# A change to a kernel

A Trainium2 kernel in raw Bass. Each change is traced through the code before it is run; then its result is given, and at the end why.

## The inputs

From the reference program:

~~~python
D_MODEL = 2048
BATCH = 1
SEQ = 256
DEPTH = 1
GRID_W = 64
CTX_LEN = 256
EPS = 1e-6
F32 = jnp.float32
SSD_D_INNER = 2048
SSD_HEADDIM = 64
SSD_HEADS = SSD_D_INNER // SSD_HEADDIM
SSD_GROUPS = 4
SSD_STATE = 128
SSD_CHUNK = 128
SSD_CONV = 5
SSD_GN = SSD_GROUPS * SSD_STATE
SSD_XBC = SSD_D_INNER + 2 * SSD_GN
HY_WIDTH = 2048
HY_ORDER = 2
HY_SHORT = 3
HY_EMB = 33
HY_BANDS = (HY_EMB - 1) // 2
HY_FILTER_HIDDEN = 64
HY_DECAY_TARGET = 1e-2
HY_FAST_DECAY_PCT = 0.3
HY_SLOW_DECAY_PCT = 1.5
N_BRANCH = 2
COL_Z = 0
COL_XBC = COL_Z + SSD_D_INNER
COL_DT = COL_XBC + SSD_XBC
COL_HY = COL_DT + 2 * SSD_HEADS
COL_GATE = COL_HY + (HY_ORDER + 1) * HY_WIDTH
IN_COLS = COL_GATE + N_BRANCH * D_MODEL
MOE_GROUPS = 4
MOE_PER_GROUP = 4
MOE_EXPERTS = MOE_GROUPS * MOE_PER_GROUP
MOE_HIDDEN = 512
MOE_TOPK = 2
kernel_name = 'hybrid_ssd_hyena_hmoe_dit_block'
~~~

The reference program's inputs, by name, type and shape:

~~~text
x: float32 [1, 256, 2048]
c: float32 [1, 2048]
ctx: float32 [1, 256, 2048]
c_ctx: float32 [2048]
ada_w: float32 [1, 2048, 12288]
ada_b: float32 [1, 12288]
norm1_g: float32 [1, 2048]
w_in: float32 [1, 2048, 15424]
ssd_conv_w: float32 [1, 5, 3072]
ssd_conv_b: float32 [1, 3072]
ssd_dt_bias: float32 [1, 2, 32]
ssd_a_log: float32 [1, 2, 32]
ssd_d: float32 [1, 32]
ssd_norm_g: float32 [1, 2048]
w_ssd_out: float32 [1, 2048, 2048]
hy_conv_w: float32 [1, 3, 6144]
hy_conv_b: float32 [1, 6144]
hy_f_w1: float32 [1, 33, 64]
hy_f_b1: float32 [1, 64]
hy_f_freq1: float32 [1, 64]
hy_f_w2: float32 [1, 64, 64]
hy_f_b2: float32 [1, 64]
hy_f_freq2: float32 [1, 64]
hy_f_w3: float32 [1, 64, 8192]
hy_bias: float32 [1, 2, 2048]
w_hy_out: float32 [1, 2048, 2048]
gate_b: float32 [1, 4096]
w_o: float32 [1, 2048, 2048]
norm2_g: float32 [1, 2048]
moe_w_rg: float32 [1, 2048, 4]
moe_b_rg: float32 [1, 4]
moe_w_re: float32 [1, 2048, 16]
moe_b_re: float32 [1, 16]
moe_w_gate: float32 [1, 16, 2048, 512]
moe_w_up: float32 [1, 16, 2048, 512]
moe_w_down: float32 [1, 16, 512, 2048]
final_g: float32 [2048]
~~~

## The kernel

This version passes the check below. Parts that the changes do not touch are left out, as marked.

~~~python
import math
from contextlib import ExitStack
import numpy as np
import concourse.bass as bass
from concourse import mybir
F32 = mybir.dt.float32
F32R = mybir.dt.float32r
ACT = mybir.ActivationFunctionType
ALU = mybir.AluOpType
AX_X = mybir.AxisListType.X
ds = bass.ds
P = 128
D = 2048
L = 256
KT = D // P
TT = L // P
GRID_W = 64
ROWS = L // GRID_W
EPS = 1e-6
HEADS, HDIM, GROUPS, STATE, CONV = 32, 64, 4, 128, 5
GH = HEADS // GROUPS
GC = GH * HDIM
# ... lines 23 to 25 left out
COL_DT = COL_XBC + XBC
COL_HY = COL_DT + 2 * HEADS
HY_SHORT = 3
COL_GATE = COL_HY + 3 * D
FILT, EMB = 64, 33
EXPERTS, PER, HID = 16, 4, 512
MG = EXPERTS // PER
SUB = 1024
RAW, HL = 8, 4
# ... lines 35 to 42 left out
VEC_AT, _n = {}, 0
for _name, _rows in VEC_ROWS:
    VEC_AT[_name] = _n
# ... lines 46 to 68 left out
    at = L / 2 - 0.5 - n
# ... lines 70 to 83 left out
        self.sem, self.base, self.i, self.per, self.local = sem, 0, None, 0, 0
    def inc(self, ins):
        ins.then_inc(self.sem, 1)
        self.local += 1
        return self.at()
    def at(self, back=0):
        n = self.base + self.local - back
        return n if self.i is None else self.i * self.per + n
    def own(self, eng, ins):
        eng.wait_ge(self.sem, self.inc(ins))
    def enter(self, i, per, start=0):
        self.base, self.local, self.i, self.per = self.base + self.local - start * per, 0, i, per
    def leave(self, end):
        assert self.local == self.per, (self.local, self.per)
        self.base, self.local, self.i = self.base + end * self.per, 0, None
class Box:
    pass
# ... lines 101 to 104 left out
        self.k, self.done = k, 0
        self.full = [sem(f"raw_full{s}") for s in range(RAW)]
        self.slots_free = sem("slots_free")
        self.w_used, self.hi_ready, self.lo_ready = sem("w_used"), sem("hi_ready"), sem("lo_ready")
        self.base = 0
    def slot(self, j, a):
        return self.k.raw[:, j % RAW, :].rearrange("p (a n) -> p a n", a=a)
    def hi(self, j, a):
        return self.k.w_hi[:, j % HL, :].rearrange("p (a n) -> p a n", a=a)
    def lo(self, j, a):
        return self.k.w_lo[:, j % HL, :].rearrange("p (a n) -> p a n", a=a)
# ... lines 116 to 120 left out
        base = self.base if used is self.lo_ready else 0
# ... lines 122 to 137 left out
    def split_hi(self, act, i, per, j):
        self.wait_full(act, i, per, j)
        act.wait_ge(self.w_used, i * per + (j + 1 + self.base))
        act.activation(self.k.w_hi[:, j % HL, :], self.k.raw[:, j % RAW, :], ACT.Copy).then_inc(self.hi_ready, 1)
    def split_lo(self, dve, i, per, j):
        dve.wait_ge(self.hi_ready, i * per + (j + 1 + self.base))
        dve.tensor_tensor(self.k.w_lo[:, j % HL, :], self.k.raw[:, j % RAW, :],
                          self.k.w_hi[:, j % HL, :].bitcast(F32), ALU.subtract).then_inc(self.lo_ready, 1)
def mm3(pe, out, lhs, rhs, start, stop):
    pe.matmul(out, lhs[0], rhs[0], start=start, stop=False)
    pe.matmul(out, lhs[0], rhs[1], start=False, stop=False)
    return pe.matmul(out, lhs[1], rhs[0], start=False, stop=stop)
def build(nc, io, consts):
    ctx = ExitStack()
    with ctx:
# ... lines 153 to 155 left out
        def place(name, shape, dt=F32, at=None):
            size = -(-4 * int(np.prod(shape[1:])) // 32) * 32
            where = addr[0] if at is None else at
            t = nc.alloc_sbuf_tensor_at(name, list(shape), dt, offset=where)
            assert where + size <= end, (name, where + size - end)
            if at is None:
                addr[0] += size
            k.where[name] = (where, where + size)
            return t
# ... lines 165 to 168 left out
        def sems(phase, *names):
            return [sem(f"{phase}_{n}") for n in names]
        k.where = {}
        k.pool_turn = sem("pool_turn")
        k.own = Steps(sem("dve_own"))
        k.psum = [ctx.enter_context(nc.psum_tensor(f"bank{b}", [P, 512], F32)) for b in range(8)]
# ... lines 175 to 177 left out
        k.h_hi = place("h_hi", [P, 2, KT, L], F32R)
        k.h_lo = place("h_lo", [P, 2, KT, L], F32R)
        k.tri = place("tri", [P, 6, P])
        k.ident, k.upper, k.lower, k.below, k.above, k.ones = (k.tri[:, n, :] for n in range(6))
        k.vcol = place("vcol", [P, VEC_SLOTS * P])
# ... lines 183 to 187 left out
        st = Stream(k, sem)
        def vec(name, tile, of=None):
            c = VEC_AT[name] + tile
            return k.vcol[:, c:c + 1] if of is None else k.vcol[of, c:c + 1]
        ada_w = wview(io["ada_w"][0])
        w_in = wview(io["w_in"][0])
# ... lines 194 to 210 left out
        def z_src(i, j):
            return row_src(w_in, 0, GC, i, j)
# ... lines 213 to 221 left out
        full = place("p1_full", [P, 4, 512], at=k.where["p1_toks"][0])
# ... lines 223 to 225 left out
        (s.in_rows, s.in_c, s.in_tok, s.in_small, s.colT, s.cols, s.cact, s.raw_used, s.mrow, s.mT, s.mod, s.act, s.h1mm, s.h1arg, s.hm, s.tokT, s.xt, s.fulls, s.hi, s.lo, s.norm) = sems(
            "p1", "in_rows", "in_c", "in_tok", "in_small", "colT", "cols", "cact", "raw_used", "mrow", "mT", "mod", "act",
            "h1mm", "h1arg", "hm", "tokT", "xt", "fulls", "hi", "lo", "norm")
# ... lines 229 to 422 left out
            def _(sp):
                sp.dma_start(wdt[:], w_in[:, :, COL_DT:COL_HY]).then_inc(s.wdt, 16)
                st.feed(sp, 6, 8, xbc_src, st.lo_ready, lambda j: ada_src(2, j))
                sp.wait_ge(s.wdt, 16)
            @block.gpsimd
            def _(pool):
                pool.memset(pad[:], 0.0).then_inc(s.zeroed, 1)
# ... lines 430 to 447 left out
                def turn(i, p):
                    pe.wait_ge(s.silud, i * 4 + 2 * p + 4)
                    pe.wait_ge(s.tok_copied, i * 4 + 2 * p + 2)
                    for c in range(2):
                        for t in range(4):
                            tr = pe.transpose(k.psum[4 + 2 * p + c][:, t * P:(t + 1) * P],
                                              k.xbc_act[:, 2 * p + c, t * P:(t + 1) * P], k.ident)
                        tr.then_inc(s.turned, 1)
# ... lines 456 to 567 left out
        ch, cl = k.where["h_hi"][0] + 4 * KT * L, k.where["h_lo"][0] + 4 * KT * L
# ... lines 569 to 592 left out
        brow = place("p3_brow", [P, 512], at=after("p3_arow"))
# ... lines 594 to 603 left out
        with nc.Block() as block:
            @block.sync
            def _(sp):
                sp.dma_start(bc[:, 0:2, :], io["ssd_dt_bias"].rearrange("a b h -> a (b h)")[0]
                             .partition_broadcast(P).rearrange("p (b h) -> p b h", b=2)).then_inc(s.bc, 16)
                sp.dma_start(bc[:, 2:4, :], io["ssd_a_log"].rearrange("a b h -> a (b h)")[0]
                             .partition_broadcast(P).rearrange("p (b h) -> p b h", b=2)).then_inc(s.bc, 16)
                sp.dma_start(bc[:, 4, :], io["ssd_d"][0].partition_broadcast(P)).then_inc(s.bc, 16)
                st.feed(sp, GROUPS, 32, lambda i, j: ada_src(i + 2, j), s.ada_used, lambda j: z_src(0, j))
# ... lines 613 to 770 left out
            def _(dve):
# ... lines 772 to 814 left out
                with dve.Fori(0, GROUPS) as g:
# ... lines 816 to 887 left out
                    dve.sem_inc(s.ydone, 1)
                    own.leave(GROUPS)
        st.done += 128
        k.ys_hi = place("ys_hi", [P, KT, L], F32R, at=free)
        k.ys_lo = place("ys_lo", [P, KT, L], F32R, at=after("ys_hi"))
        low = after("ys_lo")
        gz = place("p4_gz", [P, TT, GC], at=low)
# ... lines 895 to 905 stand in the diff
                    return w_in[:, 4 * j:4 * j + 4, ds(i * 256 + COL_GATE + half * D, 256)]
# ... lines 907 to 1030 stand in the diff
            s = Box()
            s.gated, s.merged = sems(
                f"p{phase}", "gated", "merged")
            with nc.Block() as block:
                @block.sync
                def _(sp):
                    st.feed(sp, 8, 8, src, st.lo_ready, following)
                @block.tensor
                def _(pe):
                    with pe.Fori(0, 8) as i:
                        for j in range(8):
# ... lines 1042 to 1046 left out
                            for c in range(2):
                                for kk in range(4):
# ... lines 1049 to 1051 left out
                                    cols = slice(c * P, (c + 1) * P)
# ... lines 1053 to 1057 left out
                def _(act):
                    act.sem_inc(s.gated, 1)
                    with act.Fori(0, 8) as i:
                        for j in range(8):
                            st.split_hi(act, i, 8, j)
                            if j == 7:
                                act.wait_ge(s.merged, i + 1)
                                for c in range(2):
                                    ins = act.activation(
                                        g[:, c, :], k.psum[c][:, 0:L], ACT.Sigmoid,
                                        bias=k.vcol[:, ds(i * 2 + (VEC_AT["gate_b"] + half * KT + c), 1)])
                                ins.then_inc(s.gated, 1)
                @block.vector
                def _(dve):
                    own = k.own
                    dve.sem_inc(s.merged, 1)
                    def merge(i):
# ... lines 1075 to 1088 left out
                    with dve.Fori(1, 8) as i:
# ... lines 1090 to 1093 left out
                        for j in range(4, 8):
                            st.split_lo(dve, i, 8, j)
                        own.leave(8)
# ... lines 1097 to 1159 stand in the diff
        decay = place("p6_decay", [P, 4, 512], at=after("p6_idft"))
        assert after("p6_decay") <= ch + 4 * KT * L
        brow = place("p6_brow", [1, 512], at=k.where["tri"][0] + 4 * P)
# ... lines 1163 to 1167 left out
        fold = place("p6_fold", [P, 4, 2, P], at=after("p6_x2"))
        tok = place("p6_tok", [P, 2, 512], at=after("p6_fold"))
        hs = place("p6_hs", [P, 4, 512], at=after("p6_tok"))
# ... lines 1171 to 1194 stand in the diff
                        pool.dma_start(w3[b * FILT:(b + 1) * FILT, :], w3_d[:, o, b, cols]).then_inc(s.w3, 16)
                    pool.dma_start(brow[:], io["hy_bias"][0, o:o + 1, cols]).then_inc(s.w3, 16)
                def load_decay(i):
                    pool.dma_start(decay[:], consts["decay"][:, :, i * 512:(i + 1) * 512]).then_inc(s.decay, 16)
                def fold_v(i):
# ... lines 1200 to 1203 left out
                    pool.tensor_tensor(fold[:, :, 1, :], v[:, :, 0:P], v[:, :, 255:127:-1],
                                       ALU.subtract).then_inc(s.folded, 1)
                def fold_z(i):
                    pool.wait_ge(s.z2, i + 1)
                    pool.wait_ge(s.turned, 2 * i + 1)
                    pool.tensor_tensor(fold[:, :, 0, :], x1[:, :, 0:P], x1[:, :, 255:127:-1], ALU.add)
                    pool.tensor_tensor(fold[:, :, 1, :], x1[:, :, 0:P], x1[:, :, 255:127:-1],
                                       ALU.subtract).then_inc(s.folded, 1)
# ... lines 1212 to 1228 stand in the diff
                pool.dma_start(spec[:], consts["spec"]).then_inc(s.tables, 16)
# ... lines 1230 to 1242 stand in the diff
                        fold_v(i)
# ... lines 1244 to 1255 stand in the diff
                                kt = 4 * q + kk
                                cols = slice(c * P, (c + 1) * P)
                                mm = mm3(pe, k.psum[2 * (b % 2) + c][:, 0:L],
                                         (st.hi(j, 4)[:, kk, cols], st.lo(j, 4)[:, kk, cols]),
# ... lines 1260 to 1265 stand in the diff
                    for m in range(4):
                        if m >= 2:
                            pe.wait_ge(s.hmul, 4 * n + m - 1)
                        f = slice((m % 2) * FILT, (m % 2 + 1) * FILT)
                        pe.matmul(k.psum[6 + m % 2][:], k.hmid[f, (m // 2) * P:(m // 2 + 1) * P], w3[f, :],
                                  start=True, stop=True).then_inc(s.hgen, 1)
# ... lines 1272 to 1285 left out
                def turn(n):
                    pe.wait_ge(s.folded, n + 1)
                    if n % 2 == 0 and n:
                        pe.wait_ge(s.full, n // 2)
                    for part in range(2):
                        for c in range(4):
                            tr = pe.transpose(k.psum[4 + part][:, c * P:(c + 1) * P], fold[:, c, part, :], k.ident)
                    tr.then_inc(s.turned, 1)
# ... lines 1294 to 1306 left out
                for i in range(5):
                    first, second = 2 * i - 2, 2 * i - 1
                    for pp in range(lanes(i)):
# ... lines 1310 to 1324 left out
                        if i < 4 and pp == 4:
                            filters(2 * i)
                            turn(2 * i)
                        if i < 4 and pp == 5:
# ... lines 1329 to 1337 stand in the diff
                        for c in range(2):
                            dst = pad[:, c, :].rearrange("p (r n) -> p r n", r=ROWS)[:, :, 2:2 + GRID_W]
                            ins = act.activation(dst, k.psum[2 * (b % 2) + c][:, 0:L]
                                                 .rearrange("p (r n) -> p r n", r=ROWS), ACT.Copy)
                    else:
                        g = b - 24
                        act.wait_ge(s.folded, 7)
# ... lines 1345 to 1351 stand in the diff
                def absolute(n):
                    act.wait_ge(s.hmul, 4 * n + 4)
                    act.activation(ktab[:], hs[:], ACT.Abs).then_inc(s.nabs, 1)
                def keep_spectrum(n):
                    for m in range(4):
                        act.wait_ge(s.kmm, 4 * n + m + 1)
                        act.activation(ktab[:, m, :], k.psum[6 + m % 2][:], ACT.Copy).then_inc(s.kcopy, 1)
                def keep_turned(n):
# ... lines 1360 to 1364 left out
                    ins.then_inc(s.tcopied, 1)
                def highs(i):
                    act.wait_ge(s.full, i + 1)
                    act.activation(k.ys_hi[:, 4 * i:4 * i + 4, :], x2[:], ACT.Copy).then_inc(s.hi, 1)
                for i in range(5):
                    first, second = 2 * i - 2, 2 * i - 1
# ... lines 1371 to 1380 stand in the diff
                            absolute(second)
                        if i and pp == 3:
# ... lines 1383 to 1389 left out
                            keep_turned(2 * i)
                copy_out(NB - 1)
# ... lines 1392 to 1400 stand in the diff
                    i, part, half = b // 6, b % 6 // 2, b % 2
                    dve.wait_ge(s.padded, b + 1)
# ... lines 1403 to 1419 left out
                    for t in (1, 2):
                        for c in range(2):
# ... lines 1422 to 1424 left out
                            if t == 1:
                                own.inc(ins)
# ... lines 1427 to 1433 stand in the diff
                        dve.wait_ge(s.decay, 16 * (n // 2) + 16)
                    if n:
                        dve.wait_ge(s.vmm, n)
                    for m in range(4):
                        dve.wait_ge(s.hgen, 4 * n + m + 1)
                        dve.tensor_tensor(hs[:, m, :], k.psum[6 + m % 2][:], decay[:, m, :],
                                          ALU.mult).then_inc(s.hmul, 1)
# ... lines 1441 to 1453 stand in the diff
                    kre, kim = [ktab[:, 0, :], ktab[:, 1, :]], [ktab[:, 2, :], ktab[:, 3, :]]
                    yre, yim = [hs[:, 0, :], hs[:, 1, :]], [hs[:, 2, :], hs[:, 3, :]]
# ... lines 1456 to 1477 left out
                def scaled(n, x):
# ... lines 1479 to 1483 left out
                def lows(i):
                    dve.wait_ge(s.hi, i + 1)
                    own.own(dve, dve.tensor_tensor(k.ys_lo[:, 4 * i:4 * i + 4, :], x2[:],
                                                   k.ys_hi[:, 4 * i:4 * i + 4, :].bitcast(F32), ALU.subtract))
                for i in range(5):
                    first, second = 2 * i - 2, 2 * i - 1
                    for pp in range(lanes(i)):
# ... lines 1491 to 1498 left out
                        if b > 24:
                            merge(b - 25)
# ... lines 1501 to 1519 stand in the diff
        gated_projection(7, 1, hyo_src, lambda j: wo_src(0, j))
        hh = k.where["h_hi"][0]
# ... lines 1522 to 1529 left out
        (s.in_b, s.hi, s.lo, s.read) = sems(
            "p9", "in_b", "hi", "lo", "read")
        with nc.Block() as block:
            @block.sync
            def _(sp):
                st.feed(sp, 4, 8, wo_src, st.lo_ready, None)
            @block.gpsimd
            def _(pool):
                for n, dst in enumerate((gt1, sh2, sc2, gt2)):
                    pool.dma_start(dst[:], k.ada_rows[n * D:(n + 1) * D].partition_broadcast(P)).then_inc(s.in_b, 16)
                    if n == 0:
                        pool.dma_start(k.x[:], io["x"][0].rearrange("(t p) d -> p t d", p=P)).then_inc(s.in_b, 16)
                pool.wait_ge(s.in_b, 80)
            @block.tensor
            def _(pe):
                with pe.Fori(0, 4) as i:
                    pe.wait_ge(s.read, i + 1)
                    for j in range(8):
                        pe.wait_ge(st.lo_ready, i * 8 + j + 1 + st.base)
                        pe.wait_ge(s.lo, j + 1)
                        for kk in range(2):
                            kt = 2 * j + kk
                            for t in range(TT):
                                tok = slice(t * P, (t + 1) * P)
# ... lines 1554 to 1557 left out
            def _(act):
                for j in range(8):
                    act.activation(k.ys_hi[:, 2 * j:2 * j + 2, :], k.merged[:, 2 * j:2 * j + 2, :],
                                   ACT.Copy).then_inc(s.hi, 1)
                    st.split_hi(act, 0, 8, j)
                with act.Fori(1, 4) as i:
                    for j in range(8):
                        st.split_hi(act, i, 8, j)
            @block.vector
            def _(dve):
                own = k.own
                dve.sem_inc(s.read, 1)
                def residual(i):
# ... lines 1571 to 1575 left out
                    for t in range(TT):
                        cols = k.x[:, t, ds(i * 512, 512)]
# ... lines 1578 to 1601 left out
        full = place("p10_full", [P, 4, L], at=after("p10_wr"))
# ... lines 1603 to 1615 left out
        first = nc.alloc_sbuf_tensor_at("first", [P, MG], mybir.dt.int32, offset=after("lcomb"))
        assert after("lcomb") + 4 * MG <= end
        k.macc = place("macc", [P, TT, D], at=k.where["h2"][0])
        squares = place("squares", [P, TT, D], at=hh)
# ... lines 1620 to 1660 left out
            def _(sp):
                sp.wait_ge(s.first, 1)
                base = [sp.value_load(first[0:1, q:q + 1], min_val=0, max_val=EXPERTS - PER) for q in range(MG)]
                for n in range(24 * EXPERTS):
                    if n >= RAW:
                        sp.wait_ge(st.lo_ready, n - RAW + 1 + st.base)
                    st.load(sp, n, expert_src(n, base))
                for t in range(TT):
                    sp.wait_ge(s.ready, t + 1)
                    sp.dma_start(io["out"][0, t * P:(t + 1) * P, :], k.x[:, t, :]).then_inc(s.stored, 16)
                sp.wait_ge(s.stored, 16 * TT)
# ... lines 1672 to 1735 left out
                def project(e, slab, q, bank):
                    n = slab(e, q)
                    pe.wait_ge(st.lo_ready, n + 1 + st.base)
                    for kk in range(2):
                        kt = 2 * q + kk
                        for t in range(tiles_of(e)):
                            mm = mm3(pe, k.psum[bank + t][:], acts(e, kt, t),
                                     (st.hi(n, 2)[:, kk, :], st.lo(n, 2)[:, kk, :]), kt == 0, kt == KT - 1)
                    mm.then_inc(st.w_used, 1)
# ... lines 1745 to 2070 left out
def kernel(**inputs):
# ... lines 2072 to 2075 left out
    for name, value in inputs.items():
# ... lines 2077 to 2080 left out
        io[name] = nc.dram_tensor("in_" + name, a.shape, F32, kind="ExternalInput").ap()
# ... lines 2082 to 2084 left out
    io["out"] = nc.dram_tensor("out", (1, L, D), F32, kind="ExternalOutput").ap()
# ... lines 2086 to 2088 left out
~~~

## The check

Each version is built for the chip and then run in the instruction-level simulator with its race detector on. The run must end, and the outputs must be finite and agree with the reference within bounds. A version can fail by a data race, a semaphore race, a deadlock, NaN or inf, wrong values, a read of memory that it has not written, or a refusal by the build. The simulator fills memory that was never written with NaN and refuses most reads of bytes that still belong to an earlier tile. The race detector takes semaphore waits and drains, with what follows from them, as order. Queue order serves between TensorE's matmuls and transposes, except in the row-tile case below; on another engine it does not order a compute instruction's write after an earlier compute instruction's read, whatever the distance. It also counts as data races, when nothing orders them, two engines on one PSUM bank and 32-partition quadrant, reads included; two matmuls from different row tiles of one tiling mode into one bank and quadrant; and two Pool instructions in which different Q7 cores both read or both write the same 16 partitions, the cores being counted from each operand's start partition. A wait on an engine's compute instruction covers its earlier compute instructions. Most reads of SBUF or PSUM bytes last written under another tensor's name are refused, padding included.

## Change 1, to the kernel above

~~~diff
--- before.py
+++ after.py
@@ -895,11 +895,10 @@
         sq = place("p4_sq", [P, GC], at=after("p4_gz"))
         full4 = place("p4_full", [P, 4, L], at=after("p4_sq"))
         nrm = place("p4_nrm", [P, 8], at=after("p4_full"))
-        s = Box()
-        (s.gate, s.yz, s.sq, s.ms, s.root, s.scaled, s.turned, s.full, s.hi,
-         s.lo) = sems(
-            "p4", "gate", "yz", "sq", "ms", "root", "scaled", "turned", "full",
-            "hi", "lo")
+        k.merged = place("merged", [P, KT, L], at=cl)
+        z = Box()
+        (z.gate, z.yz, z.sq, z.ms, z.root, z.scaled, z.turned, z.full, z.hi, z.lo, z.sig, z.kept, z.kept0) = sems(
+            "p4", "gate", "yz", "sq", "ms", "root", "scaled", "turned", "full", "hi", "lo", "sig", "kept", "kept0")
         def gate_out_src(half, w_out):
             def src(i, j):
                 if j < 4:
@@ -907,124 +906,27 @@
                 return w_out[:, 4 * (j - 4):4 * (j - 4) + 4, ds(i * 256, 256)]
             return src
         w_ssd = wview(io["w_ssd_out"][0])
-        def ssd_out_src(i, j):
-            return w_ssd[:, 4 * (j % 4):4 * (j % 4) + 4, ds(i * 512 + (j // 4) * 256, 256)]
+        def gate_src(g, q):
+            return w_in[:, 4 * q:4 * q + 4, ds(g * 256 + COL_GATE, 256)]
+        def ssd_out_src(b, q):
+            return w_ssd[:, 4 * q:4 * q + 4, b * 256:(b + 1) * 256]
+        def hy_src(j):
+            i, part, b = j // 24, j % 24 // 8, j % 8
+            return w_in[:, 4 * (b % 4):4 * (b % 4) + 4, ds(i * 512 + COL_HY + part * D + (b // 4) * 256, 256)]
+        GATE0, OUT0, HY0, GATE1 = 32, 36, 68, 164
+        def out_step(n):
+            return ((0, 0), (0, 1), (0, 2), (1, 0), (1, 1), (1, 2), (0, 3), (1, 3))[n] if n < 8 else (n // 4, n % 4)
+        def branch_src(i, n):
+            if n < GATE0:
+                return z_src(n // 8, n % 8)
+            if n < OUT0:
+                return gate_src(0, n - GATE0)
+            if n < HY0:
+                return ssd_out_src(*out_step(n - OUT0))
+            if n < GATE1:
+                return hy_src(n - HY0)
+            return gate_src(1 + (n - GATE1) // 4, n % 4)
         hyo_src = gate_out_src(1, wview(io["w_hy_out"][0]))
-        with nc.Block() as block:
-            @block.sync
-            def _(sp):
-                st.feed(sp, GROUPS, 8, z_src, st.lo_ready, lambda j: ssd_out_src(0, j))
-            @block.tensor
-            def _(pe):
-                def project(i):
-                    pe.wait_ge(s.gate, i + 1)
-                    for j in range(8):
-                        pe.wait_ge(st.lo_ready, i * 8 + j + 1 + st.base)
-                        for kk in range(2):
-                            kt = 2 * j + kk
-                            for t in range(TT):
-                                tok = slice(t * P, (t + 1) * P)
-                                mm = mm3(pe, k.psum[t][:], (k.h_hi[:, 0, kt, tok], k.h_lo[:, 0, kt, tok]),
-                                         (st.hi(j, 2)[:, kk, :], st.lo(j, 2)[:, kk, :]), kt == 0, kt == KT - 1)
-                        mm.then_inc(st.w_used, 1)
-                def turn(i):
-                    pe.wait_ge(s.scaled, i + 1)
-                    pe.wait_ge(s.full, i + 1)
-                    for c in range(4):
-                        for t in range(TT):
-                            tr = pe.transpose(k.psum[2 + c // 2][:, (c % 2) * L + t * P:(c % 2) * L + (t + 1) * P],
-                                              gz[:, t, c * P:(c + 1) * P], k.ident)
-                    tr.then_inc(s.turned, 1)
-                project(0)
-                with pe.Fori(1, GROUPS) as i:
-                    project(i)
-                    turn(i - 1)
-                turn(GROUPS - 1)
-            @block.scalar
-            def _(act):
-                act.sem_inc(s.gate, 1)
-                def gate(i):
-                    act.wait_ge(st.w_used, i * 8 + 8 + HL + st.base)
-                    act.wait_ge(s.turned, i + 1)
-                    for t in range(TT):
-                        ins = act.activation(gz[:, t, :], k.psum[t][:], ACT.Silu)
-                    ins.then_inc(s.gate, 1)
-                def squares(i):
-                    act.wait_ge(s.yz, i + 1)
-                    for t in range(TT):
-                        if t == 1:
-                            act.wait_ge(s.sq, i * 2 + 1)
-                        act.activation(sq[:], gz[:, t, :], ACT.Square, accum_out=nrm[:, t:t + 1]).then_inc(s.sq, 1)
-                def root(i):
-                    act.wait_ge(s.ms, i + 1)
-                    act.activation(nrm[:, 4:6], nrm[:, 2:4], ACT.Sqrt).then_inc(s.root, 1)
-                def highs(i):
-                    act.wait_ge(s.full, i + 2)
-                    act.wait_ge(s.lo, i + 1)
-                    act.activation(k.ys_hi[:, ds(i * 4, 4), :], full4[:], ACT.Copy).then_inc(s.hi, 1)
-                for j in range(8):
-                    st.split_hi(act, 0, 8, j)
-                with act.Fori(1, GROUPS) as i:
-                    for j in range(4):
-                        st.split_hi(act, i, 8, j)
-                    gate(i - 1)
-                    st.split_hi(act, i, 8, 4)
-                    squares(i - 1)
-                    st.split_hi(act, i, 8, 5)
-                    root(i - 1)
-                    for j in (6, 7):
-                        st.split_hi(act, i, 8, j)
-                    highs(i - 1)
-                gate(GROUPS - 1)
-                squares(GROUPS - 1)
-                root(GROUPS - 1)
-                highs(GROUPS - 1)
-            @block.vector
-            def _(dve):
-                own = k.own
-                dve.sem_inc(s.turned, 1)
-                dve.sem_inc(s.full, 1)
-                dve.sem_inc(s.lo, 1)
-                def gated(i):
-                    dve.wait_ge(s.gate, i + 2)
-                    dve.tensor_tensor(gz[:], gz[:], k.y[:, :, ds(i * GC, GC)], ALU.mult).then_inc(s.yz, 1)
-                def norm(i):
-                    dve.wait_ge(s.sq, i * 2 + 2)
-                    dve.tensor_scalar(nrm[:, 2:4], nrm[:, 0:2], 1.0 / GC, EPS, ALU.mult, ALU.add).then_inc(s.ms, 1)
-                    dve.wait_ge(s.root, i + 1)
-                    own.own(dve, dve.reciprocal(nrm[:, 6:8], nrm[:, 4:6]))
-                    for t in range(TT):
-                        ins = dve.tensor_scalar(gz[:, t, :], gz[:, t, :], nrm[:, 6 + t:7 + t], None, ALU.mult)
-                    ins.then_inc(s.scaled, 1)
-                def lows(i):
-                    dve.wait_ge(s.turned, i + 2)
-                    for c in range(4):
-                        ins = dve.tensor_scalar(full4[:, c, :], k.psum[2 + c // 2][:, (c % 2) * L:(c % 2) * L + L],
-                                                k.vcol[:, ds(i * 4 + (VEC_AT["ssd_norm_g"] + c), 1)], None, ALU.mult)
-                    ins.then_inc(s.full, 1)
-                    dve.wait_ge(s.hi, i + 1)
-                    dve.tensor_tensor(k.ys_lo[:, ds(i * 4, 4), :], full4[:],
-                                      k.ys_hi[:, ds(i * 4, 4), :].bitcast(F32), ALU.subtract).then_inc(s.lo, 1)
-                for j in range(8):
-                    st.split_lo(dve, 0, 8, j)
-                with dve.Fori(1, GROUPS) as i:
-                    own.enter(i, 1, 1)
-                    for j in range(4):
-                        st.split_lo(dve, i, 8, j)
-                    gated(i - 1)
-                    for j in (4, 5):
-                        st.split_lo(dve, i, 8, j)
-                    norm(i - 1)
-                    for j in (6, 7):
-                        st.split_lo(dve, i, 8, j)
-                    lows(i - 1)
-                    own.leave(GROUPS)
-                gated(GROUPS - 1)
-                norm(GROUPS - 1)
-                lows(GROUPS - 1)
-        st.done += 32
-        st.base += 32
-        k.merged = place("merged", [P, KT, L], at=cl)
         def gated_projection(phase, half, src, following):
             g = place(f"p{phase}_g", [P, 2, L], at=low)
             prod = place(f"p{phase}_prod", [P, 2, L], at=after(f"p{phase}_g"))
@@ -1097,63 +999,6 @@
                     merge(7)
             st.done += 64
             st.base += 64
-        def hy_src(j):
-            i, part, b = j // 24, j % 24 // 8, j % 8
-            return w_in[:, 4 * (b % 4):4 * (b % 4) + 4, ds(i * 512 + COL_HY + part * D + (b // 4) * 256, 256)]
-        def hy_gate_src(i, j):
-            if j < 96:
-                return hy_src(j)
-            g, q = (j - 96) // 4, j % 4
-            return w_in[:, 4 * q:4 * q + 4, ds(g * 256 + COL_GATE, 256)]
-        s = Box()
-        (s.merged,) = sems("p5", "merged")
-        with nc.Block() as block:
-            @block.sync
-            def _(sp):
-                st.feed(sp, 4, 8, ssd_out_src, st.lo_ready, lambda j: hy_src(j))
-            @block.tensor
-            def _(pe):
-                with pe.Fori(0, 4) as i:
-                    for j in range(8):
-                        half = j // 4
-                        if j % 4 == 0:
-                            pe.wait_ge(s.merged, i * 2 + half + 1)
-                        pe.wait_ge(st.lo_ready, i * 8 + j + 1 + st.base)
-                        for c in range(2):
-                            for kk in range(4):
-                                kt = 4 * (j % 4) + kk
-                                cols = slice(c * P, (c + 1) * P)
-                                mm = mm3(pe, k.psum[2 * half + c][:, 0:L],
-                                         (st.hi(j, 4)[:, kk, cols], st.lo(j, 4)[:, kk, cols]),
-                                         (k.ys_hi[:, kt, :], k.ys_lo[:, kt, :]), kt == 0, kt == KT - 1)
-                        mm.then_inc(st.w_used, 1)
-            @block.scalar
-            def _(act):
-                act.sem_inc(s.merged, 2)
-                def keep(i, half):
-                    act.wait_ge(st.w_used, i * 8 + 4 * half + 4 + HL + st.base)
-                    for c in range(2):
-                        ins = act.activation(k.merged[:, ds(i * 4 + 2 * half + c, 1), :],
-                                             k.psum[2 * half + c][:, 0:L].unsqueeze(1), ACT.Copy)
-                    ins.then_inc(s.merged, 1)
-                for j in range(8):
-                    st.split_hi(act, 0, 8, j)
-                with act.Fori(1, 4) as i:
-                    for j in range(4):
-                        st.split_hi(act, i, 8, j)
-                    keep(i - 1, 0)
-                    for j in range(4, 8):
-                        st.split_hi(act, i, 8, j)
-                    keep(i - 1, 1)
-                keep(3, 0)
-                keep(3, 1)
-            @block.vector
-            def _(dve):
-                with dve.Fori(0, 4) as i:
-                    for j in range(8):
-                        st.split_lo(dve, i, 8, j)
-        st.done += 32
-        st.base += 32
         fwd = place("p6_fwd", [P, 4, P], at=ch)
         spec = place("p6_spec", [P, 4, P], at=after("p6_fwd"))
         idft = place("p6_idft", [P, 4, L], at=after("p6_spec"))
@@ -1171,24 +1016,27 @@
         ktab = place("p6_ktab", [P, 4, 512], at=after("p6_hs"))
         s = Box()
         (s.zeroed, s.tables, s.w3, s.decay, s.padded, s.conved, s.folded, s.turned,
-         s.tcopied, s.hgen, s.hmul, s.nabs, s.nadd, s.nsum, s.bias, s.bfly, s.kmm, s.kcopy, s.umm, s.prod, s.vmm,
+         s.tcopied, s.hgen, s.hmul, s.nabs, s.nadd, s.nsum, s.bfly, s.kmm, s.kcopy, s.umm, s.prod, s.vmm,
          s.z2, s.full, s.hi, s.merged, s.pool) = sems(
             "p6", "zeroed", "tables", "w3", "decay", "padded", "conved", "folded",
-            "turned", "tcopied", "hgen", "hmul", "nabs", "nadd", "nsum", "bias", "bfly", "kmm", "kcopy", "umm", "prod",
+            "turned", "tcopied", "hgen", "hmul", "nabs", "nadd", "nsum", "bfly", "kmm", "kcopy", "umm", "prod",
             "vmm", "z2", "full", "hi", "merged", "pool")
         w3_d = io["hy_f_w3"][0].rearrange("f (o b n) -> f o b n", o=2, b=2)
         LEAD = (CONV - HY_SHORT) // 2
-        NB = 32
+        NB = 31
         def lanes(i):
-            return 6 if i < 4 else 8
+            return 6 if i < 4 else 7
         with nc.Block() as block:
             @block.sync
             def _(sp):
-                st.feed(sp, 1, 128, hy_gate_src, st.lo_ready, lambda j: hyo_src(0, j))
+                st.feed(sp, 1, 192, branch_src, st.lo_ready, lambda j: hyo_src(0, j))
             @block.gpsimd
             def _(pool):
+                pool.wait_ge(z.lo, GROUPS)
                 pool.memset(pad[:], 0.0).then_inc(s.zeroed, 1)
                 def load_filter(n):
+                    if n:
+                        pool.wait_ge(s.bfly, n)
                     o = n % 2
                     cols = slice((n // 2) * 512, (n // 2) * 512 + 512)
                     for b in range(2):
@@ -1212,17 +1060,8 @@
                 def absolute_sum(n):
                     pool.wait_ge(s.nabs, n + 1)
                     pool.tensor_tensor(ktab[:, 0:2, :], ktab[:, 0:2, :], ktab[:, 2:4, :], ALU.add).then_inc(s.pool, 1)
-                    pool.wait_ge(s.pool, 2 * n + 1)
+                    pool.wait_ge(s.pool, n + 1)
                     pool.tensor_tensor(ktab[:, 0, :], ktab[:, 0, :], ktab[:, 1, :], ALU.add).then_inc(s.nadd, 1)
-                def butterfly(n):
-                    pool.wait_ge(s.bias, n + 1)
-                    pool.tensor_tensor(ktab[:, 0:2, :], hs[:, 0::2, :], hs[:, 1::2, :], ALU.add)
-                    pool.tensor_tensor(ktab[:, 2:4, :], hs[:, 0::2, :], hs[:, 1::2, :],
-                                       ALU.subtract).then_inc(s.pool, 1)
-                    pool.wait_ge(s.pool, 2 * n + 2)
-                    pool.tensor_tensor(hs[:, 0::3, :], ktab[:, 0::2, :], ktab[:, 1::2, :], ALU.add)
-                    pool.tensor_tensor(hs[:, 1:3, :], ktab[:, 0::2, :], ktab[:, 1::2, :],
-                                       ALU.subtract).then_inc(s.bfly, 1)
                 load_filter(0)
                 load_decay(0)
                 pool.dma_start(fwd[:], consts["fwd"]).then_inc(s.tables, 16)
@@ -1230,13 +1069,11 @@
                 pool.dma_start(idft[:], consts["idft"]).then_inc(s.tables, 16)
                 for i in range(5):
                     if i:
-                        butterfly(2 * i - 2)
                         load_filter(2 * i - 1)
                         fold_z(i - 1)
                         absolute_sum(2 * i - 1)
                         if i < 4:
                             load_decay(i)
-                        butterfly(2 * i - 1)
                     if i < 4:
                         if i:
                             load_filter(2 * i)
@@ -1244,12 +1081,67 @@
                         absolute_sum(2 * i)
             @block.tensor
             def _(pe):
+                def z_round(i):
+                    if i >= 2:
+                        pe.wait_ge(z.gate, i - 1)
+                    for j in range(8):
+                        n = 8 * i + j
+                        pe.wait_ge(st.lo_ready, n + 1 + st.base)
+                        for kk in range(2):
+                            kt = 2 * j + kk
+                            for t in range(TT):
+                                tok_ = slice(t * P, (t + 1) * P)
+                                mm = mm3(pe, k.psum[4 * (i % 2) + t][:], (k.h_hi[:, 0, kt, tok_], k.h_lo[:, 0, kt, tok_]),
+                                         (st.hi(n, 2)[:, kk, :], st.lo(n, 2)[:, kk, :]), kt == 0, kt == KT - 1)
+                        mm.then_inc(st.w_used, 1)
+                def z_turn(i):
+                    pe.wait_ge(z.scaled, i + 1)
+                    if i:
+                        pe.wait_ge(z.full, i)
+                    for c in range(4):
+                        for t in range(TT):
+                            tr = pe.transpose(k.psum[2 + c // 2][:, (c % 2) * L + t * P:(c % 2) * L + (t + 1) * P],
+                                              gz[:, t, c * P:(c + 1) * P], k.ident)
+                    tr.then_inc(z.turned, 1)
+                def quarter(n, q, banks, a):
+                    pe.wait_ge(st.lo_ready, n + 1 + st.base)
+                    for c in range(2):
+                        for kk in range(4):
+                            kt = 4 * q + kk
+                            cols = slice(c * P, (c + 1) * P)
+                            mm = mm3(pe, k.psum[banks + c][:, 0:L],
+                                     (st.hi(n, 4)[:, kk, cols], st.lo(n, 4)[:, kk, cols]),
+                                     (a[0][:, kt, :], a[1][:, kt, :]), kt == 0, kt == KT - 1)
+                    mm.then_inc(st.w_used, 1)
+                def out_slab(n):
+                    b, q = out_step(n)
+                    if b < 2 and q == 0:
+                        pe.wait_ge(z.gate, GROUPS)
+                    if b == 2 and q == 0:
+                        pe.wait_ge(z.kept0, 1)
+                    if b > 2 and q == 0:
+                        pe.wait_ge(z.kept, b - 2)
+                    if b < 2:
+                        pe.wait_ge(z.lo, q + 1)
+                    quarter(OUT0 + n, q, 4 + 2 * (b % 2), (k.ys_hi, k.ys_lo))
+                z_round(0)
+                for i in range(1, GROUPS):
+                    z_round(i)
+                    z_turn(i - 1)
+                pe.wait_ge(z.gate, GROUPS - 1)
+                for q in range(4):
+                    quarter(GATE0 + q, q, 0, (k.h_hi[:, 0], k.h_lo[:, 0]))
+                for n in range(32):
+                    out_slab(n)
+                    if n == 2:
+                        z_turn(GROUPS - 1)
+                pe.wait_ge(z.sig, 1)
                 pe.wait_ge(s.tables, 48)
                 def project(b):
                     if b >= 2:
                         pe.wait_ge(s.padded, b - 1)
                     for q in range(4):
-                        j = 4 * b + q
+                        j = HY0 + 4 * b + q
                         pe.wait_ge(st.lo_ready, j + 1 + st.base)
                         for c in range(2):
                             for kk in range(4):
@@ -1260,6 +1152,8 @@
                                          (k.h_hi[:, 0, kt, :], k.h_lo[:, 0, kt, :]), kt == 0, kt == KT - 1)
                         mm.then_inc(st.w_used, 1)
                 def filters(n):
+                    if n == 0:
+                        pe.wait_ge(z.kept, 7)
                     pe.wait_ge(s.w3, 48 * n + 48)
                     if n:
                         pe.wait_ge(s.prod, n)
@@ -1329,9 +1223,58 @@
                             norms(2 * i)
             @block.scalar
             def _(act):
+                def gate(i):
+                    act.wait_ge(st.w_used, 8 * i + 8 + HL + st.base)
+                    if i:
+                        act.wait_ge(z.turned, i)
+                    for t in range(TT):
+                        ins = act.activation(gz[:, t, :], k.psum[4 * (i % 2) + t][:], ACT.Silu)
+                    ins.then_inc(z.gate, 1)
+                def squares(i):
+                    act.wait_ge(z.yz, i + 1)
+                    for t in range(TT):
+                        if t == 1:
+                            act.wait_ge(z.sq, i * 2 + 1)
+                        act.activation(sq[:], gz[:, t, :], ACT.Square, accum_out=nrm[:, t:t + 1]).then_inc(z.sq, 1)
+                def root(i):
+                    act.wait_ge(z.ms, i + 1)
+                    act.activation(nrm[:, 4:6], nrm[:, 2:4], ACT.Sqrt).then_inc(z.root, 1)
+                def z_highs(i):
+                    act.wait_ge(z.full, i + 1)
+                    act.activation(k.ys_hi[:, 4 * i:4 * i + 4, :], full4[:], ACT.Copy).then_inc(z.hi, 1)
+                def first_gate():
+                    act.wait_ge(st.w_used, GATE0 + 4 + HL + st.base)
+                    for c in range(2):
+                        bias = VEC_AT["gate_b"] + c
+                        ins = act.activation(k.merged[:, c, :], k.psum[c][:, 0:L], ACT.Sigmoid,
+                                             bias=k.vcol[:, bias:bias + 1])
+                    ins.then_inc(z.sig, 1)
+                def keep(b):
+                    act.wait_ge(st.w_used, OUT0 + (8 if b == 1 else 4 * b + 4) + HL + st.base)
+                    for c in range(2):
+                        ins = act.activation(k.merged[:, 2 * b + c, :], k.psum[4 + 2 * (b % 2) + c][:, 0:L], ACT.Copy)
+                    ins.then_inc(z.kept, 1)
+                for n in range(HY0):
+                    st.split_hi(act, 0, 192, n)
+                    i = n // 8
+                    if n <= 38:
+                        if 2 <= i and n % 8 == 1:
+                            z_highs(i - 2)
+                        if i and n % 8 == 3:
+                            gate(i - 1)
+                        if i and n % 8 == 4:
+                            squares(i - 1)
+                        if i and n % 8 == 5:
+                            root(i - 1)
+                    if n == 39:
+                        first_gate()
+                    if n == 41:
+                        z_highs(GROUPS - 1)
+                    if n >= 47 and n % 4 == 2:
+                        keep((n - 46) // 4)
                 act.wait_ge(s.zeroed, 1)
                 def copy_out(b):
-                    act.wait_ge(st.w_used, 4 * b + 4 + HL + st.base)
+                    act.wait_ge(st.w_used, HY0 + 4 * b + 4 + HL + st.base)
                     if b < 24:
                         if b:
                             act.wait_ge(s.conved, b)
@@ -1345,7 +1288,7 @@
                         if g >= 2:
                             act.wait_ge(s.merged, g - 1)
                         for c in range(2):
-                            bias = VEC_AT["gate_b"] + 2 * g + c
+                            bias = VEC_AT["gate_b"] + 2 * (g + 1) + c
                             ins = act.activation(v[:, 2 * (g % 2) + c, :], k.psum[2 * (b % 2) + c][:, 0:L], ACT.Sigmoid,
                                                  bias=k.vcol[:, bias:bias + 1])
                     ins.then_inc(s.padded, 1)
@@ -1371,10 +1314,10 @@
                     for pp in range(lanes(i)):
                         b = 6 * i + pp
                         for q in range(3):
-                            st.split_hi(act, 0, 128, 4 * b + q)
+                            st.split_hi(act, 0, 192, HY0 + 4 * b + q)
                         if b:
                             copy_out(b - 1)
-                        st.split_hi(act, 0, 128, 4 * b + 3)
+                        st.split_hi(act, 0, 192, HY0 + 4 * b + 3)
                         if i and pp == 1:
                             keep_spectrum(first)
                         if i and pp == 2:
@@ -1392,9 +1335,51 @@
             @block.vector
             def _(dve):
                 own = k.own
+                def gated(i):
+                    dve.wait_ge(z.gate, i + 1)
+                    dve.tensor_tensor(gz[:], gz[:], k.y[:, :, i * GC:(i + 1) * GC], ALU.mult).then_inc(z.yz, 1)
+                def norm(i):
+                    dve.wait_ge(z.sq, i * 2 + 2)
+                    dve.tensor_scalar(nrm[:, 2:4], nrm[:, 0:2], 1.0 / GC, EPS, ALU.mult, ALU.add).then_inc(z.ms, 1)
+                    dve.wait_ge(z.root, i + 1)
+                    own.own(dve, dve.reciprocal(nrm[:, 6:8], nrm[:, 4:6]))
+                    for t in range(TT):
+                        ins = dve.tensor_scalar(gz[:, t, :], gz[:, t, :], nrm[:, 6 + t:7 + t], None, ALU.mult)
+                    ins.then_inc(z.scaled, 1)
+                def z_lows(i):
+                    dve.wait_ge(z.turned, i + 1)
+                    if i:
+                        dve.wait_ge(z.lo, i)
+                    for c in range(4):
+                        ins = dve.tensor_scalar(full4[:, c, :], k.psum[2 + c // 2][:, (c % 2) * L:(c % 2) * L + L],
+                                                vec("ssd_norm_g", 4 * i + c), None, ALU.mult)
+                    ins.then_inc(z.full, 1)
+                    dve.wait_ge(z.hi, i + 1)
+                    dve.tensor_tensor(k.ys_lo[:, 4 * i:4 * i + 4, :], full4[:],
+                                      k.ys_hi[:, 4 * i:4 * i + 4, :].bitcast(F32), ALU.subtract).then_inc(z.lo, 1)
+                def first_out():
+                    dve.wait_ge(z.sig, 1)
+                    dve.wait_ge(st.w_used, OUT0 + 7 + HL + st.base)
+                    for c in range(2):
+                        ins = dve.tensor_tensor(k.merged[:, c, :], k.merged[:, c, :], k.psum[4 + c][:, 0:L], ALU.mult)
+                    ins.then_inc(z.kept0, 1)
+                for n in range(HY0):
+                    st.split_lo(dve, 0, 192, n)
+                    i = n // 8
+                    if n <= 38:
+                        if 2 <= i and n % 8 == 1:
+                            z_lows(i - 2)
+                        if i and n % 8 == 3:
+                            gated(i - 1)
+                        if i and n % 8 == 5:
+                            norm(i - 1)
+                    if n == 41:
+                        z_lows(GROUPS - 1)
+                    if n == 45:
+                        first_out()
                 def splits(b):
                     for q in range(4):
-                        st.split_lo(dve, 0, 128, 4 * b + q)
+                        st.split_lo(dve, 0, 192, HY0 + 4 * b + q)
                 def rows_of(a):
                     return a.rearrange("p (r n) -> p r n", r=ROWS)
                 def conv(b):
@@ -1427,7 +1412,7 @@
                     ins.then_inc(s.conved, 1)
                 def merge(g):
                     dve.wait_ge(s.padded, 24 + g + 1)
-                    m = k.merged[:, 2 * g:2 * g + 2, :]
+                    m = k.merged[:, 2 * g + 2:2 * g + 4, :]
                     dve.tensor_tensor(m, m, v[:, 2 * (g % 2):2 * (g % 2) + 2, :], ALU.mult).then_inc(s.merged, 1)
                 def decayed(n):
                     if n % 2 == 0:
@@ -1441,13 +1426,17 @@
                 def inv_norm(n, c):
                     at = 40 + 4 * (n % 2) + c
                     return k.small[:, at:at + 1]
-                def bias(n):
+                def taps(n):
                     dve.wait_ge(s.nsum, n + 1)
                     own.inc(dve.tensor_tensor(brow[:], brow[:], k.psum[6][0:1, :], ALU.mult))
                     at = 40 + 4 * (n % 2)
                     own.inc(dve.reciprocal(k.small[:, at:at + 4], k.psum[7][:, 0:4]))
                     dve.wait_ge(own.sem, own.at())
-                    dve.tensor_tensor(hs[0:1, 0, :], hs[0:1, 0, :], brow[:], ALU.add).then_inc(s.bias, 1)
+                    own.own(dve, dve.tensor_tensor(hs[0:1, 0, :], hs[0:1, 0, :], brow[:], ALU.add))
+                    own.inc(dve.tensor_tensor(ktab[:, 0:2, :], hs[:, 0::2, :], hs[:, 1::2, :], ALU.add))
+                    own.own(dve, dve.tensor_tensor(ktab[:, 2:4, :], hs[:, 0::2, :], hs[:, 1::2, :], ALU.subtract))
+                    dve.tensor_tensor(hs[:, 0::3, :], ktab[:, 0::2, :], ktab[:, 1::2, :], ALU.add)
+                    dve.tensor_tensor(hs[:, 1:3, :], ktab[:, 0::2, :], ktab[:, 1::2, :], ALU.subtract).then_inc(s.bfly, 1)
                 def product(n):
                     dve.wait_ge(s.umm, n + 1)
                     re, im = [k.psum[4][:], k.psum[5][:]], [k.psum[6][:], k.psum[7][:]]
@@ -1501,19 +1490,19 @@
                         elif b:
                             conv(b - 1)
                         if i and pp == 0:
-                            bias(first)
+                            taps(first)
                         if i and pp == 1:
                             product(first)
                         if i and pp == 2:
                             scaled(first, x1).then_inc(s.z2, 1)
                             decayed(second)
                         if i and pp == 3:
-                            bias(second)
+                            taps(second)
                         if i and pp == 4:
                             product(second)
-                merge(7)
-        st.done += 128
-        st.base += 128
+                merge(6)
+        st.done += 192
+        st.base += 192
         w_o = wview(io["w_o"][0])
         def wo_src(i, j):
             return row_src(w_o, 0, 512, i, j)
~~~

### Trace

1. Hunks in order.
- p4 set-up: `k.merged` placed at `cl` earlier; box `z` adds `sig`, `kept`, `kept0`.
- Sources: `branch_src` is one stream of 192 slabs: z 0-31, gate 0 at 32-35, ssd-out 36-67 (reordered by `out_step`), hyena 68-163, gates 164-191. The p4 block is removed.
- The p5 block is removed with `s.merged`.
- p6: `s.bias` dropped, `NB = 31`, last lane 7; Pool waits `z.lo` before the memset and `s.bfly` in `load_filter`.
- Pool: `s.pool` count n+1; `butterfly` removed.
- PE: `z_round` (banks 0/1, 4/5), `z_turn` (2/3), `quarter` (0/1; 4/5, 6/7), offsets `HY0`, `z.kept` wait in `filters(0)`.
- ACT: `gate`, `squares`, `root`, `z_highs`, `first_gate`, `keep` over n < 68; bias g+1.
- DVE: `gated`, `norm`, `z_lows`, `first_out`; `merge` on columns 2g+2; `taps` replaces `bias`; `merge(6)`; base += 192.

2. The ring. `w_used` carries an offset of `HL` = 4, as the old `gate` wait `i * 8 + 8 + HL` shows. `split_hi(n)` waits `w_used >= n + 1`, so PE has finished slabs 0..n-4. PE slab n needs `split_lo(n)`, which needs `split_hi(n)`. An ACT wait placed after `split_hi(n)` may only need PE slabs up to n.

3. Schedule of `keep`. The condition is `n >= 47 and n % 4 == 2`. For n in 47..67 this holds at 50, 54, 58, 62, 66, giving b = (n-46)//4 = 1, 2, 3, 4, 5. Each call adds 1 to `z.kept`, so `z.kept` ends at 5. No other printed line calls `keep` or increments `z.kept`. `keep(6)` and `keep(7)` would need n = 70 and 74, beyond `range(HY0)`. In the ACT loop the lines between the `split_hi` calls of `HY0 + 4 * b + q` are printed as context and hold no `keep`; the remaining unprinted lines there are unchanged code from a version that had no `z`.

4. Do the `out_slab` waits progress? Slab index is 36 + n, with b = n//4 for n ≥ 8.
- b = 2 (slab 44) waits `z.kept0 >= 1`. `first_out` runs on DVE after `split_lo(45)`. `split_lo(45)` needs `split_hi(45)`, which needs slabs up to 41, and those precede 44. `first_out` needs `OUT0 + 7` = 43 slabs (0..42); slab 42 is (0,3), the end of b = 0. It also needs `z.sig`, given at ACT n = 39. This closes, provided slab 42's `z.lo >= 4` arrives (step 6).
- b = 3 (slab 48) waits `z.kept >= 1`, from `keep(1)` after `split_hi(50)`. `split_hi(50)` needs slabs up to 46, which precede 48. `keep(1)` needs 44 slabs. It is met.
- b = 4 (slab 52) waits `kept >= 2`: `keep(2)` after `split_hi(54)`, needing slabs up to 50, and 48 slabs done. It is met.
- b = 7 (slab 64) waits `kept >= 5`: `keep(5)` after `split_hi(66)`, needing slabs up to 62, and 36 + 24 = 60 slabs. It is met, and it is the last increment.

5. `filters(0)` waits `pe.wait_ge(z.kept, 7)`. PE calls it unconditionally at `i < 4 and pp == 4` with i = 0. The semaphore is at 5 by step 3 and nothing raises it further. PE has by then issued `project(0..4)` at most and stops for ever. DVE blocks in `decayed(0)` on `s.hgen`; SP blocks in the feed. Blocks 6 and 7 of `merged` (tiles 12..15) are also never written, but their first read is `merge(5)`, far after the stall.

6. Is there an earlier stall in the z part?
- `gate(i-1)` at n = 8i+3 needs 8i slabs done and `z.turned >= i-1`. `z_turn(i-2)` is issued after `z_round(i-1)` and needs `z.scaled >= i-1`, given at DVE n = 8(i-1)+5, and `z.full >= i-2`, given at n = 8(i-1)+1. Both come earlier.
- `z_round(2)` waits `z.gate >= 1`, from n = 11; `z_round(3)` waits 2, from n = 19.
- `z_lows(0)` at DVE n = 17 needs `z_turn(0)`, which follows slab 15; `z_highs(0)` at ACT n = 17 follows `split_hi(17)`, needing slab 13. DVE's `split_lo(17)` needs only that `split_hi`. `z.full` is given before the `z.hi` wait, so there is no cycle.
- `gate(3)` at n = 35 needs `turned >= 3`: `z_turn(2)` precedes slab 32. Slab 32 waits `z.gate >= 3` from n = 27. Slab 36 waits `z.gate >= 4`.
- `z_turn(3)` after slab 38 needs `scaled >= 4` (DVE n = 37, `root(3)` at ACT n = 37 needing slabs to 33) and `full >= 3` (n = 33).
- `z_lows(3)` and `z_highs(3)` at n = 41 need `split_hi(41)`, slabs to 37. `z.lo = 4` then arrives before slab 42.
The z part runs through.

7. Is a race met before the stall?
- Banks 0/1: `z_round(2)` after `gate(0)`, the gate quarters after `gate(2)`, `project(0)` after `z.sig >= 1`.
- Banks 4/5: `z_round(3)` after `gate(1)`; b = 0 after `gate(3)`; b = 2 after `first_out`; b = 4 after `keep(2)`; b = 6 after `kept >= 4`.
- Banks 6/7: b = 3, 5, 7 after `keep(1)`, `keep(3)`, `keep(5)`.
- Banks 2/3: `z_turn(i)` after `z.full >= i`; `project(1)` follows slab 42's `z.lo >= 4`.
- `full4`: rewritten by `z_lows(i)` after `z.lo >= i`, which follows the `z.hi` wait covering ACT's read.
- `gz`: `gate(i)` writes after `turned >= i`, which follows `scaled`, `sq` and `yz`. `nrm[:, 0:2]` is rewritten after `yz`, through the same chain back to `scaled`.
- `sq`: t = 0 of round i follows `z.yz`, downstream of `norm(i-1)`'s wait on `z.sq`.
- `merged` and `fwd`/`spec`/`idft`/`decay` lie in the second halves of `h_lo`/`h_hi` (`cl`, `ch`); the Pool loads come after `z.lo >= 4`. The placement of `pad`, `w3` and neighbours against `gz`, `full4`, `k.y` is left out.
- `fold_v(0)` on Pool and `conv` are unchanged in their waits.
No printed access before `filters(0)` is left unordered.

8. Remaining places. `load_filter(n)` waits `s.bfly >= n`, which `taps(n-1)` gives after reading `brow`; `absolute_sum` now has one `s.pool` increment per call, matching n+1. In `taps` the operands are SBUF tiles starting at partition 0 with `own` waits between the read-after-write pairs. All of this lies after the stall. No new SBUF is allocated beyond the existing `merged`; the semaphore count changes by about +1.

9. Weighing. The wait `z.kept >= 7` against five increments is certain on every schedule and is reached early in the hyena part. The unwritten `merged` tiles come later and are not reached. An overlap from an unprinted placement is only possible. The run is expected to hang at PE's `filters(0)`.

Verdict before the run: it deadlocks (chance of passing: 3 in 100).

### Result

The version deadlocked.

~~~text
DeadlockException: Deadlock detected!
simulate(): machine quiescent with 22 timeline(s) still parked — deadlock:
  core 0 I-10789: parked on SemWait { wait: SyncWait { sync_type: semaphore, id: 192, ant_name: Some("p6_hgen"), wait_mode: sem_ge_imm, wait_value: Some(1), wait_reg: None }, receive_overhead_ns: 7 }
  core 0 I-4257: parked on SemWait { wait: SyncWait { sync_type: semaphore, id: 113, ant_name: Some("lo_ready"), wait_mode: sem_ge_imm, wait_value: Some(141), wait_reg: None }, receive_overhead_ns: 0 }
  core 0 I-4571: parked on SemWait { wait: SyncWait { sync_type: semaphore, id: 194, ant_name: Some("p6_nabs"), wait_mode: sem_ge_imm, wait_value: Some(1), wait_reg: None }, receive_overhead_ns: 35 }
[cut]
~~~

## Trying a fix

Step 5 found this fault: PE stops at `pe.wait_ge(z.kept, 7)` with five increments given. `p6_hgen` 1 is then DVE's wait in `decayed(0)`, and `p6_nabs` 1 is Pool's in `absolute_sum(0)`. `lo_ready` 141 is likely SP's feed; the message is cut. A repair must supply `keep(6)` and `keep(7)`.

~~~diff
--- before.py
+++ after.py
@@ -1316,4 +1316,6 @@
                         for q in range(3):
                             st.split_hi(act, 0, 192, HY0 + 4 * b + q)
+                        if b < 2:
+                            keep(6 + b)
                         if b:
                             copy_out(b - 1)
~~~

`keep(6)` follows `split_hi` of slab 70 and needs 64 finished slabs; `keep(7)` follows slab 74 and needs 68. Neither needs PE to pass a slab that waits for it, so `z.kept` reaches 7 before `filters(0)`, and tiles 12 to 15 of `merged` are written. No space or semaphore is added. The remaining risk is a fault that the stall hid: the moved butterfly in `taps`, or a left-out placement overlapping `ys_hi`, `ys_lo` or `merged`. Chance of passing: 82 in 100.

The patched version passed the check.

The run confirms that `keep(6)` and `keep(7)` at b = 0 and 1 bring `z.kept` to 7 before `filters(0)`, and that no fault behind the stall fails the check. The patch cures the fault: it issues the missing copies of tiles 12 to 15 and leaves the wait and the fusion of the phases as they were. It gives up no part of the change and was not run on a chip.

## Why change 1 failed

The deciding rule comes from the code: a wait value must be reachable by the increments issued. Before the change every copy-out of `merged` was issued: the loop gave `keep(i - 1, 0)` and `keep(i - 1, 1)`, and `keep(3, 0)` and `keep(3, 1)` followed it.

A chip would hang too (not run): the wait is unsatisfiable, which the Trainium skill's "Debugging Trainium Hangs" lists as a cause of hangs.

The trace in hindsight. Steps 3 and 5 decided it. Step 7 is true but incomplete in "Banks 6/7: b = 3, 5, 7 after `keep(1)`, `keep(3)`, `keep(5)`": b = 1 also writes banks 6/7, first at slab 39. No printed line of the block uses those banks before it, so no printed access is left unordered. Step 3 rested on left-out ACT lines holding no `keep`, which the deadlock supports. Step 7 left the placements of `pad` and `w3` open; the patched version does not touch them and passed the check. Step 8 is false where it calls the operands of `taps` SBUF tiles: `k.psum[6][0:1, :]` and `k.psum[7][:, 0:4]` are read from PSUM. The verdict does not rest on it.

To carry over. When fused phases place a copy-out call by a condition on the slab index, list the indices that meet it and compare the number of increments with the largest wait on that semaphore. Check also that the last blocks, which may fall past the loop's end, are still issued.
